# A change to a kernel

A Trainium2 kernel in raw Bass. Each change is traced through the code before it is run; then its result is given, and at the end why.

## The inputs

From the reference program:

~~~python
D_MODEL = 1024
BATCH = 1
SEQ = 512
DEPTH = 2
N_EVEN = (DEPTH + 1) // 2
N_ODD = DEPTH // 2
NORM_EPS = 1e-6
SSD_HEAD_DIM = 64
SSD_HEADS = 16
SSD_GROUPS = 2
SSD_HEADS_PER_GROUP = SSD_HEADS // SSD_GROUPS
SSD_STATE = 128
SSD_CHUNK = 128
CONV_WIDTH = 4
D_SSM = SSD_HEADS * SSD_HEAD_DIM
CONV_DIM = D_SSM + 2 * SSD_GROUPS * SSD_STATE
GLA_HEADS = 4
GLA_KEY_DIM = D_MODEL // 2
GLA_VAL_DIM = D_MODEL
GLA_HEAD_K = GLA_KEY_DIM // GLA_HEADS
GLA_HEAD_V = GLA_VAL_DIM // GLA_HEADS
GLA_GATE_RANK = 16
GLA_GATE_NORM = 16.0
GLA_CHUNK = 64
IN_SIZES = (D_SSM, CONV_DIM, SSD_HEADS, GLA_KEY_DIM, GLA_KEY_DIM, GLA_VAL_DIM, GLA_VAL_DIM, GLA_GATE_RANK)
IN_COLS = sum(IN_SIZES)
MIX_WIDTH = D_SSM + GLA_VAL_DIM
MLA_HEADS = 16
MLA_NOPE = 64
MLA_ROPE = 32
MLA_V = 64
MLA_Q_RANK = 384
MLA_KV_RANK = 256
ROPE_THETA = 10000.0
ATTN_BLOCK = 128
FFN_HIDDEN = -(-(8 * D_MODEL) // (3 * 256)) * 256
DEPTH_2 = 1
HG_HEADS = 8
HG_DK = 128
HG_DV = 128
HG_CHUNK = 64
RET_HEADS = 4
def setup_inputs(seed=0):
    out = dict(first_inputs(seed))
    for name, value in second_inputs(seed + 1).items():
        if name != "x":
            out[name + "_2"] = value
    return out
def setup_inputs(seed=0):
    import zlib
    import numpy as np
    out = dict(_drawn_inputs(seed))
    spreads = {}
    factors = {'ssd_norm': 2.933,
     'gla_norm': 3.985,
     'mix_norm_odd': 5.926,
     'q_lora_norm': 8.0,
     'kv_lora_norm': 6.973,
     'q_nope_norm': 8.0,
     'q_rope_norm': 8.0,
     'k_nope_norm': 8.0,
     'k_rope_norm': 8.0,
     'norm_mix_w_2': 3.226,
     'hg_norm_w_2': 24.043,
     'norm_ffn_w_2': 27.424,
     'final_norm_w_2': 7.752}
    for name, (base, spread) in spreads.items():
        noise = np.random.default_rng([zlib.crc32(name.encode()), seed]).standard_normal(out[name].shape)
        drawn = base * np.exp(spread * noise) if base else spread * noise
        out[name] = jnp.asarray(drawn.astype(out[name].dtype))
    for name, factor in factors.items():
        out[name] = (out[name] * factor).astype(out[name].dtype)
    return out
~~~

## The kernel

This version passes the check below. Parts that the changes do not touch are left out, as marked.

~~~python
import math
from contextlib import ExitStack, nullcontext
import numpy as np
import concourse.bass as bass
from concourse import mybir
F32 = mybir.dt.float32
F32R = mybir.dt.float32r
I32 = mybir.dt.int32
U32 = mybir.dt.uint32
BF16 = mybir.dt.bfloat16
ALU = mybir.AluOpType
ACT = mybir.ActivationFunctionType
AX = mybir.AxisListType
P = 128
T = 512
D = 1024
DT = D // P
NCH = T // P
# ... lines 19 to 25 left out
class Tally:
    def __init__(self, nc, ctx, name):
        self.sem = ctx.enter_context(nc.semaphore(name))
        self.base = 0
    def at(self, n):
        return self.base + n
    def close(self, n):
        self.base += n
class Chain:
    def __init__(self, tally, engine):
        self.tally, self.engine, self.n = tally, engine, 0
# ... lines 37 to 42 left out
def const_table():
# ... lines 44 to 60 left out
    out["iota"] = np.broadcast_to(s.astype(f), (P, P)).copy()
# ... lines 62 to 80 left out
    for h in range(16):
        sel[h, h * P:(h + 1) * P] = 1.0
    out["sel"] = sel
    return out
# ... lines 85 to 91 stand in the diff
    CONST_AT[_k] = (_at, _v.shape[1])
    _at += _v.shape[1]
CONST_W = _at
COL_AT, COL_W = {}, 0
# ... lines 96 to 102 left out
class Core:
    def __init__(self, nc, ctx, dram):
        self.nc, self.ctx, self.dram, self.n_tensors = nc, ctx, dram, 0
# ... lines 106 to 120 left out
        self.ps = ctx.enter_context(nc.psum_tensor("ps", [P, 8, T], F32))
        def tally(name):
            return Tally(nc, ctx, name)
# ... lines 124 to 137 left out
        self.summed = tally("summed")
# ... lines 139 to 163 left out
    def sb(self, ctx, name, shape, dt=F32):
        self.n_tensors += 1
        t = ctx.enter_context(self.nc.sbuf_tensor(f"{name}_{self.n_tensors}", shape, dt))
        self.place[t.name] = self.nc.sbuf_base - 4 * math.prod(shape[1:])
        return t
# ... lines 169 to 171 left out
    def tally(self, name):
        self.n_tallies += 1
        return self.spent.pop() if self.spent else Tally(self.nc, self.ctx, f"{name}_{self.n_tallies}")
    def spend(self, n, *tallies):
        for t in tallies:
            t.close(n)
        self.spent += tallies
# ... lines 179 to 181 left out
        at, n = CONST_AT[name]
# ... lines 183 to 186 left out
    at = CONST_AT["ident"][0]
# ... lines 188 to 191 left out
        at = slice(s * SLOT, s * SLOT + D)
# ... lines 193 to 251 left out
def root(c, act, width):
    rs = c.ps[:, RS, :]
    act.wait_ge(c.summed.sem, c.summed.at(1))
# ... lines 255 to 262 left out
class Input:
    def __init__(self, c, ctx, weight, sq=None, hi=None, lo=None):
# ... lines 265 to 296 left out
    def sum(self, pe):
        c = self.c
        pe.wait_ge(c.squares_added.sem, c.squares_added.at(DT - 1))
        pe.matmul(c.ps[:, RS, :], c.ones, c.r[:], start=True, stop=True).then_inc(c.summed.sem, 1)
    def root(self, act):
        c = self.c
        rs = c.ps[:, RS, :]
        act.wait_ge(c.summed.sem, c.summed.at(1))
# ... lines 305 to 349 left out
    at = slice(SLOT, SLOT + width)
# ... lines 351 to 354 left out
    at = slice(SLOT, SLOT + width)
# ... lines 356 to 359 left out
    def __init__(self, c, ctx, weight, width=D, whole=None, ends=None, halves=None):
# ... lines 361 to 450 left out
        at = slice(s * SLOT, s * SLOT + piece.shape[1])
# ... lines 452 to 459 left out
        at = slice(k * P, (k + 1) * P)
# ... lines 461 to 464 left out
        mm = pe.matmul(out, w_lo[:, k * P:(k + 1) * P], x_hi(k), start=False, stop=stop and k == n - 1)
# ... lines 466 to 476 left out
def linear_block(c, ctx, w, kt, nb, hi, lo, dst, add, src, then, beside, root_of, normal, more, extra=(), rest=0,
# ... lines 478 to 489 left out
    scaled, turned = scaled or takes, True
# ... lines 491 to 515 left out
    with opened(c, run) as block:
        @block.sync
        def _(sp):
            def one(i, r, q, m, s):
# ... lines 520 to 524 left out
                if extra and not head and m - loads < len(extra):
                    if m == loads:
                        sp.wait_ge(c.bank_free.sem, c.bank_free.at(2))
                    to, of, tally = extra[m - loads]
                    sp.dma_start(to, of).then_inc(tally.sem, 16)
            if head:
                for to, of, tally in extra:
                    sp.dma_start(to, of).then_inc(tally.sem, 16)
# ... lines 533 to 647 left out
        def _(pe):
# ... lines 649 to 702 left out
            if root_of:
# ... lines 704 to 706 left out
                pe.matmul(c.ps[:, RS, :], c.ones, sq[:, (nb - 1) % 4, :], start=False, stop=True).then_inc(c.summed.sem, 1)
# ... lines 708 to 967 left out
class FirstTiles:
# ... lines 969 to 973 left out
        self.made, self.cut = c.tally("first_normal"), c.tally("first_high")
# ... lines 975 to 982 left out
    def high(self, act, k):
        act.wait_ge(self.made.sem, self.made.at(k + 1))
        act.copy(self.hi(k), self.src(k)).then_inc(self.cut.sem, 1)
    def low(self, engine, k):
        engine.wait_ge(self.cut.sem, self.cut.at(k + 1))
# ... lines 988 to 995 left out
        at = slice(k * P, (k + 1) * P)
# ... lines 997 to 1007 left out
class Convolution:
# ... lines 1009 to 1014 left out
        self.summed, self.made, self.done = c.tally("conv_sum"), c.tally("conv_made"), c.tally("conv_silu")
# ... lines 1016 to 1025 left out
    def tile(self, dve, n):
# ... lines 1027 to 1030 left out
        else:
            dve.tensor_scalar(y, x[:, k, :], c.col("conv_w", 4 * k + 3), None, ALU.mult).then_inc(self.summed.sem, 1)
            self.sums += 1
        for back in range(1, 4):
            if back > 1 or n < self.EARLY:
                dve.wait_ge(self.summed.sem, self.summed.at(self.sums))
            ins = dve.scalar_tensor_tensor(y[:, back:T], x[:, k, 0:T - back], c.col("conv_w", 4 * k + 3 - back), y[:, back:T],
                                           ALU.mult, ALU.add)
            if back < 3:
                self.sums += 1
                ins.then_inc(self.summed.sem, 1)
# ... lines 1042 to 1065 left out
WID = 1280
class StateSpace:
    def __init__(self, c, ctx, small):
        self.c, self.small = c, small
        self.decay = c.sb(ctx, "decay", [P, NH, T])
# ... lines 1071 to 1075 left out
        tally = c.tally
# ... lines 1077 to 1086 left out
    def rows(self, ctx):
# ... lines 1088 to 1114 left out
    def keep_cb(self, dve, g):
        c = self.c
        dve.wait_ge(self.cb_made.sem, self.cb_made.at(g + 1))
        dve.tensor_tensor(self.cbm[:, g, :, :], c.ps[:, 4 + g, :].rearrange("p (j t) -> p j t", j=NCH),
                          c.tri.unsqueeze(1).broadcast_to([P, NCH, P]), ALU.mult).then_inc(self.cb_kept.sem, 1)
    def weights(self, dve, g, j):
        dve.wait_ge(self.cb_kept.sem, self.cb_kept.at(g + 1))
        dve.wait_ge(self.decay_made.sem, self.decay_made.at(2 * g + 2))
        to = self.decay[:, 8 * g:8 * g + 8, j * P:(j + 1) * P]
# ... lines 1124 to 1127 left out
    def sync(self, sp, m):
# ... lines 1129 to 1140 left out
        if m == 8:
            for odd in range(2):
                sp.dma_start(self.carried[64 * odd:64 * odd + 64, :, :],
                             d["acum"].rearrange("(k b) t -> k b t", b=2)[:, odd, P:T].unsqueeze(0)
                             .broadcast_to([64, DT, T - P])).then_inc(self.carried_loaded.sem, 16)
# ... lines 1146 to 1210 left out
def ssd(c, z, xbc, state, then, first, first_low, block):
# ... lines 1212 to 1215 left out
    with ExitStack() as ctx:
        tally = c.tally
        xdt = c.over(c.w_lo, "xdt", [P, NCH, D], F32)
        Bt = c.sb(ctx, "b_rows", [P, NG, CARRY, P])
        S = c.sb(ctx, "state", [P, NG, CARRY, T])
# ... lines 1221 to 1228 left out
        with nullcontext(block):
# ... lines 1230 to 1350 left out
            def _(pool):
                pool.sem_inc(c.lo_done.sem, 2)
                for n in range(2 * CARRY):
                    g, j = n // CARRY, n % CARRY
                    pool.wait_ge(x_kept.sem, x_kept.at(4 * g + j + 1))
                    pool.tensor_tensor(S[:, g, j, :].rearrange("p (h d) -> p h d", d=64),
                                       xdt[:, j, g * T:(g + 1) * T].rearrange("p (h d) -> p h d", d=64),
                                       state.to_end[:, j, 8 * g:8 * g + 8].unsqueeze(2).broadcast_to([P, 8, 64]),
# ... lines 1359 to 1370 left out
            def _(dve):
                def keep_x(n):
                    j, f = n % 4, n // 4
                    dve.wait_ge(x_turned.sem, x_turned.at(n + 1))
                    dve.tensor_tensor(xdt[:, j, f * T:(f + 1) * T].rearrange("p (h d) -> p h d", d=64),
                                      c.ps[:, 4 + n % 2, :].rearrange("p (h d) -> p h d", d=64),
                                      state.dtT[:, j, 8 * f:8 * f + 8].unsqueeze(2).broadcast_to([P, 8, 64]),
                                      ALU.mult).then_inc(x_kept.sem, 1)
                decayed = [0]
                def states(n):
                    g, j = n // CARRY, n % CARRY
                    dve.wait_ge(s_summed.sem, s_summed.at(n + 1))
                    if j:
                        dve.wait_ge(s_made.sem, s_made.at(n))
                        dve.tensor_tensor(S[:, g, j, :].rearrange("p (h d) -> p h d", d=64),
                                          S[:, g, j - 1, :].rearrange("p (h d) -> p h d", d=64),
                                          state.ends[:, j, 8 * g:8 * g + 8].unsqueeze(2).broadcast_to([P, 8, 64]), ALU.mult
# ... lines 1388 to 1475 left out
def forget_attention(c, q, k, F, v, out, roots, gate, masks, masks_loaded, fill, first, block):
    nc = c.nc
    H, LV, MASKED = 8, 7, 4
# ... lines 1479 to 1484 stand in the diff
        S = c.sb(ctx, "S", [P, 2, CARRY, P])
        sq = c.sb(ctx, "sq", [P, 2, T])
        tally = c.tally
# ... lines 1488 to 1493 stand in the diff
            tally("gated"))
        last_gated = tally("last_gated")
        def level(h, l):
            return 2 * MASKED * (h // 2) + 2 * l + h % 2 + 1
        def region(h, l):
            return 2 * (LV - MASKED) * (h // 2) + 2 * (l - MASKED) + h % 2 + 1
# ... lines 1500 to 1517 left out
        def cut(t, j):
            return t[:, j * P:(j + 1) * P]
        FILL = ((3, 3, 2, 3, 2, 3, 2, 3, 2, 3, 2, 3, 2, 3), (2, 2, 2, 1, 2, 2, 1, 2, 2, 1, 2, 2, 1, 2),
                (2, 2, 2, 1, 2, 2, 1, 2, 2, 1, 2, 2, 1, 2), (2, 1, 2, 1, 2, 1, 2, 1, 0, 0, 0, 0, 0, 0))
        TURN, STATE, OUT, SUM = [5] * (H - 1) + [3], [7] * (H - 1) + [4], [5] * (H - 1) + [6], [7] * (H - 1) + [2]
        with nullcontext(block):
            @block.sync
            def _(sp):
                fill.sync(sp)
            @block.tensor
# ... lines 1528 to 1551 stand in the diff
                        mm = pe.matmul(c.ps[rows, BASE[h % 2], right], k(h)[:, left], q(h)[:, right], start=True, stop=True)
                    mm.then_inc(region_done.sem, 1)
                def turn(h):
                    pe.wait_ge(moved.sem, moved.at(move(h, LV)))
                    if h == H - 1:
                        pe.wait_ge(c.bank_free.sem, c.bank_free.at(2 + fill.nb))
                    elif h:
                        pe.wait_ge(turn_kept.sem, turn_kept.at(h))
                        pe.wait_ge(o_free.sem, o_free.at(h // 2 * 2))
                    for j in range(CARRY):
                        mm = pe.transpose(cut(c.ps[:, TURN[h], :], j), cut(k(h), j), c.ident)
                    mm.then_inc(turned.sem, 1)
                def states(h):
                    pe.wait_ge(turn_kept.sem, turn_kept.at(h + 1))
# ... lines 1566 to 1569 left out
                    for j in range(CARRY):
                        mm = pe.matmul(cut(c.ps[:, STATE[h], :], j), cut(kendT[:, h % 2, :], j), cut(v(j), h), start=True, stop=True)
                    mm.then_inc(s_summed.sem, 1)
                def outputs(h):
                    pe.wait_ge(base_kept.sem, base_kept.at(h + 1))
# ... lines 1575 to 1577 left out
                    for j in range(NCH):
                        o = cut(c.ps[:, OUT[h], :], j)
                        mm = pe.matmul(o, cut(v(j), h), cut(A[:, h % 4, :], j), start=True, stop=j == 0)
                        if j:
                            mm = pe.matmul(o, S[:, h % 2, j - 1, :], cut(q(h), j), start=False, stop=True)
                    mm.then_inc(summed.sem, 1)
                def sum_squares(h):
                    if 0 < h < H - 1:
                        pe.wait_ge(sum_kept.sem, sum_kept.at(h))
                    pe.wait_ge(o_squared.sem, o_squared.at(h + 1))
                    pe.matmul(c.ps[:, SUM[h], :], c.ones, sq[:, h % 2, :], start=True, stop=True).then_inc(o_summed.sem, 1)
                pe.sem_inc(c.piece_free.sem, 2)
                diagonal(0)
                diagonal(1)
                for a in range(0, H, 2):
                    for l in range(LV):
# ... lines 1594 to 1597 left out
                        if a and l == 0:
                            turn(a - 2)
                            turn(a - 1)
                        if a and l in (1, 2):
# ... lines 1602 to 1613 stand in the diff
                states(H - 1)
                outputs(H - 2)
                outputs(H - 1)
                pe.wait_ge(kept.sem, kept.at(MASKED * H))
# ... lines 1618 to 1623 left out
            @block.scalar
            def _(act):
                def keep_turn(h):
                    act.wait_ge(turned.sem, turned.at(h + 1))
# ... lines 1628 to 1633 stand in the diff
                        act.wait_ge(o_summed.sem, o_summed.at(h - 1))
                    act.activation(sq[:, h % 2, :], c.ps[:, OUT[h], :], ACT.Square).then_inc(o_squared.sem, 1)
                    if h < H - 2:
                        act.copy(out(h), c.ps[:, OUT[h], :]).then_inc(o_free.sem, 1)
                def keep_sum(h):
                    act.wait_ge(o_summed.sem, o_summed.at(h + 1))
                    act.copy(k(h), c.ps[:, 7, :]).then_inc(sum_kept.sem, 1)
                def head_log(h, n):
                    act.wait_ge(sum_kept.sem, sum_kept.at(h + n))
                    act.activation(roots(h, n), roots(h, n), ACT.Ln, bias=c.eps[:], scale=1.0 / P).then_inc(o_log.sem, n)
                def head_root(h, n):
                    act.wait_ge(o_log.sem, o_log.at(h + n))
                    act.activation(roots(h, n), roots(h, n), ACT.Exp, scale=-0.5).then_inc(o_rstd.sem, n)
                def sum_log(h):
                    act.wait_ge(o_summed.sem, o_summed.at(h + 1))
                    act.activation(k(h), c.ps[:, SUM[h], :], ACT.Ln, bias=c.eps[:], scale=1.0 / P).then_inc(o_log.sem, 1)
                act.preload_act_table(ACT.Silu)
                fill.high(act, 2)
                fill.high(act, 3)
# ... lines 1653 to 1658 stand in the diff
                    if a == H - 4:
                        act.preload_act_table_set(LOG_AND_EXP)
                        head_log(0, H - 4)
                        head_root(0, H - 4)
# ... lines 1663 to 1667 left out
                        fill.high(act, fill.nb)
                        fill.high(act, fill.nb + 1)
                    outputs(a)
# ... lines 1671 to 1676 stand in the diff
                    else:
                        keep_sum(a)
                    keep_sum(a + 1)
# ... lines 1680 to 1700 left out
            def _(dve):
                dve.sem_inc(c.bank_free.sem, 2)
                def decay(h, l):
                    if l == 0:
                        dve.wait_ge(diag_done.sem, diag_done.at(h + 1))
                        dve.tensor_tensor(q(h), q(h), F(h, 1).rearrange("p h t -> p (h t)"), ALU.mult).then_inc(q_made.sem, 1)
                        return
                    w = 2 ** (l - 1)
                    if l == 1:
                        dve.wait_ge(q_made.sem, q_made.at(h + 1))
                    else:
                        dve.wait_ge(moved.sem, moved.at(move(h, l - 1)))
                        dve.wait_ge(grown.sem, grown.at(growth(h, l - 1)))
                    if l <= MASKED:
                        dve.wait_ge(level_done.sem, level_done.at(level(h, l - 1)))
                    else:
                        dve.wait_ge(region_done.sem, region_done.at(region(h, l - 1)))
                    both = key_and_query_halves(h, w)
                    dve.tensor_tensor(both, both, left_and_right_products(h, w), ALU.mult).then_inc(moved.sem, 1)
                def grow(a, l):
                    w = 2 ** (l - 1)
                    if l > 1:
# ... lines 1723 to 1744 stand in the diff
                    dve.wait_ge(s_summed.sem, s_summed.at(h + 1))
                    for j in range(CARRY):
                        n = CARRY * h + j
                        bank = cut(c.ps[:, STATE[h], :], j)
                        if j:
                            dve.wait_ge(s_made.sem, s_made.at(n))
                            dve.scalar_tensor_tensor(S[:, h % 2, j, :], S[:, h % 2, j - 1, :], dec[:, h, j:j + 1], bank,
                                                     ALU.mult, ALU.add).then_inc(s_made.sem, 1)
                        else:
                            dve.tensor_copy(S[:, h % 2, 0, :], bank).then_inc(s_made.sem, 1)
                def last_gate(h):
                    dve.wait_ge(fill.curved.sem, fill.curved.at(h + 1))
                    dve.wait_ge(o_squared.sem, o_squared.at(h + 1))
                    dve.tensor_tensor(out(h), c.ps[:, OUT[h], :], gate(h), ALU.mult).then_inc(last_gated.sem, 1)
                def normal(h):
                    if h < H - 2:
                        dve.wait_ge(gated.sem, gated.at(h + 1))
                    else:
                        dve.wait_ge(last_gated.sem, last_gated.at(h - H + 3))
# ... lines 1764 to 1772 stand in the diff
                                keep(h, l - 1)
                            decay(h, l)
                            if l == LV:
                                keep_base(h)
# ... lines 1777 to 1782 stand in the diff
                            fill.evict(dve, EVICT.index((a, l)))
                states(H - 2)
                states(H - 1)
# ... lines 1786 to 1802 left out
            @block.gpsimd
            def _(pool):
                def gated_head(h):
# ... lines 1806 to 1811 stand in the diff
                    fill.low(pool, m)
                gated_head(0)
                gated_head(1)
                fill.low(pool, 6)
                fill.low(pool, 7)
                gated_head(2)
                gated_head(3)
                gated_head(4)
# ... lines 1820 to 1827 stand in the diff
    c.spend((LV - MASKED) * H, region_done)
    c.spend(H * LV, moved)
    c.spend(H // 2 * LV, grown)
# ... lines 1831 to 1833 left out
class Decayed:
    def __init__(self, c, ctx, early, q, k, B):
# ... lines 1836 to 1838 left out
        self.A = c.sb(ctx, "scores", [P, 2, T])
        self.later = c.sb(ctx, "later", [P, P], I32)
# ... lines 1841 to 1843 left out
        tally = c.tally
        self.spread, self.grown, self.shrunk, self.gains_left, self.gains = (
            tally("spread"), tally("grown"), tally("shrunk"), tally("gains_left"), tally("gains"))
        self.decayed, self.carried, self.zeroed = tally("decayed"), tally("carried"), tally("zeroed")
# ... lines 1848 to 1853 left out
    def vector(self, dve):
        B4 = self.B[:].rearrange("p h (j w) -> p h j w", w=P)
        mid = self.middles()
        def spread(h):
# ... lines 1858 to 1860 left out
            dve.tensor_tensor(self.E[:, h % 2, 0, :].rearrange("p (n w) -> p n w", w=64), b,
                              b[:, :, 31:32].broadcast_to([P, 8, 64]), ALU.subtract).then_inc(self.spread.sem, 1)
        def decay(h):
            q, k = self.q(h), self.k(h)
            dve.wait_ge(self.grown.sem, self.grown.at(h + 1))
            dve.scalar_tensor_tensor(q, q, 128.0 ** -0.5, self.E[:, h % 2, 1, :], ALU.mult, ALU.mult).then_inc(self.decayed.sem, 1)
            dve.wait_ge(self.shrunk.sem, self.shrunk.at(h + 1))
            dve.tensor_tensor(k, k, self.E[:, h % 2, 0, :], ALU.mult).then_inc(self.decayed.sem, 1)
        spread(0)
        spread(1)
        dve.tensor_tensor(self.gain[:, 0, :, :].rearrange("p h (j x) -> p h j x", x=2),
                          B4[:, :, :, P - 1].unsqueeze(3).broadcast_to([P, 4, NCH, 2]),
                          mid.rearrange("p h (j x) -> p h j x", x=2), ALU.subtract).then_inc(self.gains_left.sem, 1)
        dve.tensor_tensor(self.gain[:, 1, :, 0:4], mid[:, :, 1:8:2], mid[:, :, 0:8:2], ALU.subtract).then_inc(self.gains_left.sem, 1)
        dve.memset(self.A[:], 0.0).then_inc(self.zeroed.sem, 1)
        dve.tensor_copy(self.later[:], self.c.tri).then_inc(self.zeroed.sem, 1)
        for h in range(4):
            decay(h)
            if h + 2 < 4:
                spread(h + 2)
    def carry(self, dve):
        for h in range(4):
            def by(to, of, gain):
                n = gain.shape[1]
                dve.tensor_tensor(to.rearrange("p (n w) -> p n w", w=64), of, gain.unsqueeze(2).broadcast_to([P, n, 64]),
# ... lines 1886 to 1911 left out
    def close(self):
        self.c.spend(4, self.spread, self.grown, self.shrunk, self.gains)
        self.c.spend(2, self.gains_left, self.zeroed)
        self.c.spend(8, self.decayed)
        self.c.spend(12, self.carried)
def direct_attention(c, x, v, out, gate, roots, fill, first, block):
    nc = c.nc
    H, W = 4, 2 * P
    with ExitStack() as ctx:
        kendT = c.sb(ctx, "kendT", [P, 2, T])
        S = c.sb(ctx, "S", [P, 2, 3, W])
        sq = c.sb(ctx, "sq", [P, 2, T])
        tally = c.tally
        scored, kept, turned, turn_kept = tally("scored"), tally("kept"), tally("turned"), tally("turn_kept")
        s_summed, s_made, summed, o_free = tally("s_summed"), tally("s_made"), tally("summed"), tally("o_free")
        o_squared, o_summed, sum_kept, o_log, o_rstd, gated = (
            tally("o_squared"), tally("o_summed"), tally("sum_kept"), tally("o_log"), tally("o_rstd"), tally("gated"))
        last_gated = tally("last_gated")
        FILL = ((7, 3, 4, 0), (6, 3, 8, 5), (6, 3, 6, 5), (0, 0, 0, 0))
        STATE, SUM = [(3, 3, 3)] * (H - 1) + [(3, 2, 7)], (7, 7, 4, 7)
        with nullcontext(block):
# ... lines 1933 to 1936 left out
            def _(pe):
                def cut(t, j):
                    return t[:, j * P:(j + 1) * P]
                def scores(h):
                    if h:
                        pe.wait_ge(kept.sem, kept.at(2 * h))
                    q, k = x.q(h), x.k(h)
                    for n in range(8):
                        rows, at = slice(64 * (n % 2), 64 * (n % 2) + 64), slice(64 * n, 64 * n + 64)
                        pe.matmul(c.ps[rows, 0, at], k[:, at], q[:, at], start=True, stop=True)
# ... lines 1947 to 1950 left out
                def turn(h):
                    if h:
                        pe.wait_ge(turn_kept.sem, turn_kept.at(h))
                    for j in range(CARRY):
                        mm = pe.transpose(cut(c.ps[:, 2, :], j), cut(x.kend(h), j), c.ident)
                    mm.then_inc(turned.sem, 1)
                def states(h, parts):
                    pe.wait_ge(turn_kept.sem, turn_kept.at(h + 1))
# ... lines 1959 to 1967 left out
                def outputs(h):
                    pe.wait_ge(kept.sem, kept.at(2 * h + 2))
# ... lines 1970 to 1980 left out
                    mm.then_inc(summed.sem, 1)
                def sum_squares(h):
# ... lines 1983 to 1986 left out
                    for y in range(2):
                        pe.wait_ge(o_squared.sem, o_squared.at(2 * h + y + 1))
                        mm = pe.matmul(c.ps[:, SUM[h], :], c.ones, sq[:, y, :], start=y == 0, stop=y == 1)
                    mm.then_inc(o_summed.sem, 1)
# ... lines 1991 to 1994 left out
                for h in range(H):
# ... lines 1996 to 2004 left out
                    if h == H - 1:
                        sum_squares(H - 2)
                        pe.wait_ge(kept.sem, kept.at(2 * H))
# ... lines 2008 to 2022 left out
            def _(act):
                def keep_turn(h):
                    act.wait_ge(turned.sem, turned.at(h + 1))
                    if h >= 2:
                        act.wait_ge(s_summed.sem, s_summed.at(CARRY * (h - 1)))
                    act.copy(kendT[:, h % 2, 0:CARRY * P], c.ps[:, 2, 0:CARRY * P]).then_inc(turn_kept.sem, 1)
                def outputs(h):
                    act.wait_ge(summed.sem, summed.at(h + 1))
                    if h:
                        act.wait_ge(o_summed.sem, o_summed.at(h))
                    for y in range(2):
                        act.activation(sq[:, y, :], c.ps[:, 5 + y, :], ACT.Square).then_inc(o_squared.sem, 1)
                    for y in range(2 if h < H - 1 else 0):
                        act.copy(out(2 * h + y), c.ps[:, 5 + y, :]).then_inc(o_free.sem, 1)
                def keep_sum(h):
                    act.wait_ge(o_summed.sem, o_summed.at(h + 1))
                    act.copy(x.k(h), c.ps[:, 7, :]).then_inc(sum_kept.sem, 1)
                def head_log(h, n):
                    act.wait_ge(sum_kept.sem, sum_kept.at(h + n))
                    act.activation(roots(h, n), roots(h, n), ACT.Ln, bias=c.eps[:], scale=1.0 / W).then_inc(o_log.sem, n)
                def head_root(h, n):
                    act.wait_ge(o_log.sem, o_log.at(h + n))
                    act.activation(roots(h, n), roots(h, n), ACT.Exp, scale=-0.5).then_inc(o_rstd.sem, n)
                def sum_log(h):
                    act.wait_ge(o_summed.sem, o_summed.at(h + 1))
                    act.activation(x.k(h), c.ps[:, SUM[h], :], ACT.Ln, bias=c.eps[:], scale=1.0 / W).then_inc(o_log.sem, 1)
# ... lines 2049 to 2091 left out
            def _(dve):
                dve.sem_inc(c.bank_free.sem, 2)
                def keep(h):
                    dve.wait_ge(scored.sem, scored.at(h + 1))
                    if h >= 2:
                        dve.wait_ge(summed.sem, summed.at(h - 1))
# ... lines 2098 to 2100 left out
                    dve.copy_predicated(chunks(x.A, up), x.later[up, :].unsqueeze(1).broadcast_to([64, NCH, P]),
                                        scored_bank(up)).then_inc(kept.sem, 1)
                    dve.copy_predicated(chunks(x.A, down)[:, :, 64:P],
                                        x.later[down, 64:P].unsqueeze(1).broadcast_to([64, NCH, 64]),
                                        scored_bank(down)[:, :, 64:P]).then_inc(kept.sem, 1)
                def states(h):
                    for j in range(CARRY):
                        n = CARRY * h + j
                        dve.wait_ge(s_summed.sem, s_summed.at(n + 1))
                        if h >= 2 and j == 0:
                            dve.wait_ge(summed.sem, summed.at(h - 1))
                        bank = c.ps[:, STATE[h][j], 0:W]
# ... lines 2113 to 2116 left out
                        else:
                            dve.tensor_copy(S[:, h % 2, 0, :], bank).then_inc(s_made.sem, 1)
                def normal(k):
# ... lines 2120 to 2123 left out
                    dve.wait_ge(o_rstd.sem, o_rstd.at(k // 2 + 1))
                    first.normal(dve, k)
                def last_gates():
                    for y in range(2):
                        t = 2 * (H - 1) + y
                        dve.wait_ge(fill.curved.sem, fill.curved.at(t + 1))
                        dve.wait_ge(o_squared.sem, o_squared.at(t + 1))
# ... lines 2131 to 2181 left out
class GatedGates:
# ... lines 2183 to 2189 left out
        self.summed, self.magnitude, self.exponential = c.tally("gk_summed"), c.tally("gk_abs"), c.tally("gk_exp")
# ... lines 2191 to 2198 left out
    def tensor(self, pe, i):
        c = self.c
        if i == 1:
            pe.wait_ge(self.w2_loaded.sem, self.w2_loaded.at(16))
            for m in range(4):
                pe.matmul(c.ps[:, 2 + m, :], self.w2[32:48, m * P:(m + 1) * P], self.small[32:48, :],
                          start=True, stop=True).then_inc(self.summed.sem, 1)
    def scalar(self, act, m):
# ... lines 2207 to 2209 left out
        if 3 <= m < 7:
            k = m - 3
            act.wait_ge(self.summed.sem, self.summed.at(k + 1))
# ... lines 2213 to 2487 left out
def latent_attention(c, then, q, oq, x_in, run):
# ... lines 2489 to 2496 left out
    with ExitStack() as ctx:
        tally = c.tally
        mats_loaded, trig_loaded = tally("mats_loaded"), tally("trig_loaded")
        made, kept, odd_kept, tiles_read = tally("made"), tally("kept"), tally("odd_kept"), tally("tiles_read")
# ... lines 2501 to 2509 left out
        scored, masked, max_made, exp_done = tally("scored"), tally("masked"), tally("max_made"), tally("exp_done")
        turned, turn_kept, weighed = tally("turned"), tally("turn_kept"), tally("weighed")
# ... lines 2512 to 2537 left out
        with nullcontext(run) as block:
# ... lines 2539 to 2589 left out
            def _(pe):
# ... lines 2591 to 2607 left out
                def keys(i):
# ... lines 2609 to 2611 left out
                    if i < 2 or i >= 4:
                        pe.wait_ge(kept.sem, kept_at(4 + i if i < 2 else 2 + i))
# ... lines 2614 to 2628 left out
                def query(h):
# ... lines 2630 to 2634 left out
                    pe.wait_ge(kept.sem, kept_at(10 + h))
# ... lines 2636 to 2648 left out
                def value(x):
# ... lines 2650 to 2652 left out
                    pe.wait_ge(kept.sem, kept_at(26 + x))
# ... lines 2654 to 2659 left out
                def score(n):
                    h, i = items[n]
                    if n < 3:
                        pe.wait_ge(kept.sem, kept_at(34 + n))
# ... lines 2664 to 2672 left out
                def turn(n):
                    i = items[n][1]
                    if n == 0:
                        pe.wait_ge(kept.sem, kept_at(37))
# ... lines 2677 to 2679 left out
                    if n >= 2:
                        pe.wait_ge(turn_kept.sem, turn_kept.at(n - 1))
                    for j in range(i + 1):
                        mm = pe.transpose(c.ps[:, 3 + n % 2, j * P:(j + 1) * P], probs[n % 3][:, j * P:(j + 1) * P], c.ident)
                    mm.then_inc(turned.sem, 1)
                def weigh(k, blocks):
                    pe.wait_ge(turn_kept.sem, turn_kept.at(8 * k + 2 * BLOCKS.index(blocks[-1]) + 2))
# ... lines 2687 to 2781 left out
            def _(act):
# ... lines 2783 to 2790 left out
                def latent_square(k):
                    act.wait_ge(kept.sem, kept_at(k))
# ... lines 2793 to 2816 left out
                def query_square(h):
                    act.wait_ge(kept.sem, kept_at(14 + h))
# ... lines 2819 to 2830 left out
                def exp(n):
                    i = items[n][1]
                    act.wait_ge(max_made.sem, max_made.at(n + 1))
                    if n >= 3:
                        act.wait_ge(turned.sem, turned.at(n - 2))
# ... lines 2836 to 2839 left out
                def keep_turn(n):
                    i = items[n][1]
                    act.wait_ge(turned.sem, turned.at(n + 1))
                    if n >= 16 and n % 8 == 0:
                        act.wait_ge(weighed.sem, weighed.at(n // 8 - 1))
                    act.copy(turned_item(n)[:, 0:(i + 1) * P], c.ps[:, 3 + n % 2, 0:(i + 1) * P]).then_inc(turn_kept.sem, 1)
# ... lines 2846 to 2904 left out
            def _(dve):
                ch = Chain(c.dve_chain, dve)
                def keep(x, dst, bank):
                    dve.wait_ge(made.sem, made.at(x + 1))
                    dve.tensor_copy(dst, c.ps[:, bank, :]).then_inc(kept.sem, 1)
                def keep_latent(x):
                    dve.wait_ge(made.sem, made.at(x + 1))
                    dve.tensor_tensor(lat[:, x, :], c.ps[:, x % 2, :], c.r[:], ALU.mult).then_inc(kept.sem, 1)
                def latent_norm(k):
                    name, col, g = (("kv_lora_norm", 0, 0), ("kv_lora_norm", 1, 0), ("k_rope_norm", 0, 1),
                                    ("q_lora_norm", 0, 2), ("q_lora_norm", 1, 2), ("q_lora_norm", 2, 2))[k]
                    dve.wait_ge(kept.sem, kept_at(k))
# ... lines 2917 to 2922 left out
                def keep_keys(i):
                    dve.wait_ge(k_squared.sem, k_squared.at(i + 1))
                    dve.tensor_copy(key[0:64, 2 * i, :], c.ps[0:64, i % 4, :]).then_inc(kept.sem, 1)
                def norm_keys(i):
                    dve.wait_ge(kept.sem, kept_at(6 + i))
# ... lines 2928 to 2934 left out
                def keep_query(h):
                    dve.wait_ge(made.sem, made.at(15 + h))
                    dve.tensor_tensor(q[:, h, :], c.ps[:, h % 4, :], trigs[:, h % 2, :], ALU.mult
                                      ).then_inc(kept.sem, 1)
                def norm_query(h):
                    dve.wait_ge(kept.sem, kept_at(14 + h))
# ... lines 2941 to 2946 left out
                def top(n):
# ... lines 2948 to 2950 left out
                    dve.tensor_tensor(block_, block_, mat["future"], ALU.add).then_inc(masked.sem, 1)
                    dve.wait_ge(masked.sem, masked.at(n + 1))
# ... lines 2953 to 3090 left out
class Rotary:
# ... lines 3092 to 3095 left out
        self.decay = c.sb(ctx, "gammas", [P, 4, T])
        self.tmp = c.sb(ctx, "rotary", [P, 2, T])
        self.trig_loaded, self.decay_loaded = c.tally("trig_loaded"), c.tally("gammas_loaded")
        self.by_sin, self.by_cos, self.turned = c.tally("by_sin"), c.tally("by_cos"), c.tally("turned")
# ... lines 3100 to 3104 left out
    def rest(self, dve):
        self.turn(dve, range(4, 8))
        dve.wait_ge(self.turned.sem, self.turned.at(16))
    def turn(self, dve, pairs):
        tmp = self.tmp
        for n in pairs:
            x1, x2 = self.qk(2 * n), self.qk(2 * n + 1)
            if n:
                dve.wait_ge(self.turned.sem, self.turned.at(2 * n))
# ... lines 3114 to 3119 left out
            dve.tensor_tensor(x1, x1, tmp[:, 1, :], ALU.subtract).then_inc(self.turned.sem, 1)
            dve.tensor_tensor(x2, x2, tmp[:, 0, :], ALU.add).then_inc(self.turned.sem, 1)
# ... lines 3122 to 3125 left out
def retention(c, qk, v, out, rotary, then):
    dec = rotary.decay
    with ExitStack() as ctx:
        A = c.sb(ctx, "scores", [P, 2, WID])
# ... lines 3130 to 3175 left out
class GatedNorm:
# ... lines 3177 to 3180 left out
        self.gated, self.summed, self.log, self.rstd = c.tally("gated"), c.tally("summed"), c.tally("log"), c.tally("rstd")
# ... lines 3182 to 3188 left out
    def roots(self, act, groups):
        c = self.c
        act.preload_act_table_set(LOG_AND_EXP)
        for g in groups:
            act.wait_ge(self.summed.sem, self.summed.at(g + 1))
# ... lines 3194 to 3232 left out
    def tensor(self, pe, i):
        c = self.c
        for g in {4: (0, 1), 8: (2, 3)}.get(i, ()):
            pe.wait_ge(self.added.sem, self.added.at(3 * g + 3))
            pe.matmul(self.rs(4 * g), c.ones, self.sums[:, g, :], start=True, stop=True).then_inc(self.summed.sem, 1)
# ... lines 3238 to 3264 left out
    def close(self):
        self.c.spend(16, self.silu, self.squared, self.gated, self.made, self.high_made, self.low_made)
        self.c.spend(12, self.added)
        self.c.spend(4, self.summed, self.log, self.rstd)
# ... lines 3269 to 3307 left out
def mix2(c, x_in, block, joint):
    d = c.dram
    hh, hl = (lambda k: c.h_hi[:, k, :]), (lambda k: c.h_lo[:, k, :])
    with ExitStack() as outer:
        y_hg = c.sb(outer, "y_hg", [P, DT, T])
        v = y_hg[:].rearrange("p (j a) t -> p j (a t)", j=NCH)
# ... lines 3314 to 3320 stand in the diff
            with ExitStack() as inner:
                F = c.sb(inner, "forget", [P, 8, T])
                with ExitStack() as gates:
# ... lines 3324 to 3341 left out
                forget_attention(c, lambda h: q[:, h, :], lambda h: f[:, h, :], lambda h, n: F[:, h:h + n, :], lambda j: v[:, j, :],
                                 lambda h: q[:, h, :], lambda h, n: f[:, h:h + n, :].rearrange("p h t -> p (h t)"),
                                 lambda h: g[:, h, :], masks, masks_loaded, fill, first, block)
                c.spend(16, masks_loaded)
# ... lines 3346 to 3394 left out
        ch, tally = self.ch, self.ch.tally
# ... lines 3396 to 3423 left out
PIECE_AT = (0, 2 * D, D, 3 * D)
# ... lines 3425 to 3433 left out
def peer_stream(c, hh, hl, out, x_in, run, block):
    nc, d = c.nc, c.dram
    w = d["w_peer_q"]
    with ExitStack() as ctx:
        tally = c.tally
# ... lines 3439 to 3510 left out
        rows = c.xT[:].rearrange("p (r s) t -> p r (s t)", r=4)
# ... lines 3512 to 3527 left out
        with run:
            @block.sync
            def _(sp):
# ... lines 3531 to 3567 left out
                sp.wait_ge(c.summed.sem, c.summed.at(1))
# ... lines 3569 to 3823 left out
            def _(pe):
                pe.sem_inc(c.mm_done.sem, 4)
                def project_raw(m):
                    to, at = c.ps[:, m % 2, :], [slice(PIECE_AT[m] + k * P, PIECE_AT[m] + (k + 1) * P) for k in range(DT)]
# ... lines 3828 to 3839 left out
                def project(m, i, x0=0, first=False):
                    to = c.ps[:, i % 2, 0:T - x0]
# ... lines 3842 to 3870 left out
                def turn_h(half):
                    for k in range(4):
                        to = c.ps[:, 6 + half, k * P:(k + 1) * P]
# ... lines 3874 to 3879 left out
                def gates(g):
# ... lines 3881 to 3884 left out
                    for s in range(SUB):
                        to = c.ps[:, 3 + r, s * P:(s + 1) * P]
# ... lines 3887 to 3963 left out
            def _(dve):
# ... lines 3965 to 3980 left out
                def best_pairs(h, t0):
                    two = slice(t0, t0 + 2)
                    for i0, i1, wide, at in PAIR_ROWS:
                        shape = [P, 2, i1 - i0, wide]
                        made = dve.tensor_tensor(
# ... lines 3986 to 4271 left out
~~~

## The check

Each version is built for the chip and then run in the instruction-level simulator with its race detector on. The run must end, and the outputs must be finite and agree with the reference within bounds. A version can fail by a data race, a semaphore race, a deadlock, NaN or inf, wrong values, a read of memory that it has not written, or a refusal by the build. The simulator fills memory that was never written with NaN and refuses most reads of bytes that still belong to an earlier tile.

## Change 1, to the kernel above

~~~diff
--- before.py
+++ after.py
@@ -85,7 +85,9 @@
 def level_masks():
     s, t = np.arange(P)[:, None], np.arange(P)[None, :]
     level = lambda w: (s // (2 * w) == t // (2 * w)) & (s % (2 * w) < w) & (t % (2 * w) >= w)
-    m = [level(w) for w in (1, 2, 4, 8)] + [(s == t) | level(16) | level(32) | level(64)]
+    base = level(16) | level(32) | level(64)
+    s, t = s % 32, t % 32
+    m = [level(w) for w in (1, 2, 4, 8)] + [base, s == t]
     return np.concatenate(m, axis=1).astype(np.int32)
 CONST_AT, _at = {}, 0
 for _k, _v in const_table().items():
@@ -1479,6 +1481,7 @@
     BASE = (2, 6)
     with ExitStack() as ctx:
         A = c.sb(ctx, "scores", [P, 4, T])
+        near = c.sb(ctx, "near_scores", [P, 4, P])
         G = c.sb(ctx, "gate_products", [P, 2, T])
         dec = c.sb(ctx, "chunk_decay", [P, H, NCH])
         kendT = c.sb(ctx, "kendT", [P, 2, CARRY * P])
@@ -1488,6 +1491,7 @@
         zeroed, diag_done, q_made, level_done, region_done = (
             tally("zeroed"), tally("diag_done"), tally("q_made"), tally("level_done"), tally("region_done"))
         moved, grown, kept, base_kept = tally("moved"), tally("grown"), tally("kept"), tally("base_kept")
+        near_placed, diag_kept = tally("near_placed"), tally("diag_kept")
         turned, turn_kept, s_summed, s_made = tally("turned"), tally("turn_kept"), tally("s_summed"), tally("s_made")
         summed, o_squared, o_free, o_summed, sum_kept, o_log, o_rstd, gated = (
             tally("summed"), tally("o_squared"), tally("o_free"), tally("o_summed"), tally("sum_kept"), tally("o_log"), tally("o_rstd"),
@@ -1528,24 +1532,30 @@
             def _(pe):
                 def diagonal(h):
                     if h >= 2:
-                        pe.wait_ge(base_kept.sem, base_kept.at(h - 1))
-                    for j in range(NCH):
-                        mm = pe.matmul(cut(c.ps[:, BASE[h % 2], :], j), cut(k(h), j), cut(q(h), j), start=True, stop=True)
+                        pe.wait_ge(kept.sem, kept.at(level(h - 2, 0)))
+                    for b in range(T // 32):
+                        rows, at = slice(32 * b % P, 32 * b % P + 32), slice(32 * b, 32 * b + 32)
+                        to = b // 4 * 32
+                        mm = pe.matmul(c.ps[rows, h % 2, to:to + 32], k(h)[:, at], q(h)[:, at], start=True, stop=True)
                     mm.then_inc(diag_done.sem, 1)
                 def scores(h, l):
                     w = 2 ** l
                     if l == 0:
                         pe.wait_ge(q_made.sem, q_made.at(h + 1))
+                        pe.wait_ge(diag_kept.sem, diag_kept.at(h + 1))
                     else:
                         pe.wait_ge(moved.sem, moved.at(move(h, l)))
                     if l < MASKED:
-                        n = level(h, l) - 1
-                        if n >= 2:
-                            pe.wait_ge(kept.sem, kept.at(n - 1))
-                        for j in range(NCH):
-                            mm = pe.matmul(cut(c.ps[:, n % 2, :], j), cut(k(h), j), cut(q(h), j), start=True, stop=True)
+                        if h >= 2 and l:
+                            pe.wait_ge(kept.sem, kept.at(level(h - 2, l)))
+                        for b in range(T // 32):
+                            rows, at = slice(32 * b % P, 32 * b % P + 32), slice(32 * b, 32 * b + 32)
+                            to = l * P + b // 4 * 32
+                            mm = pe.matmul(c.ps[rows, h % 2, to:to + 32], k(h)[:, at], q(h)[:, at], start=True, stop=True)
                         mm.then_inc(level_done.sem, 1)
                         return
+                    if l == MASKED and h >= 2:
+                        pe.wait_ge(base_kept.sem, base_kept.at(h - 1))
                     for b in range(T // (2 * w)):
                         left, right = slice(2 * w * b, 2 * w * b + w), slice(2 * w * b + w, 2 * w * (b + 1))
                         rows = slice(2 * w * b % P, 2 * w * b % P + w)
@@ -1602,12 +1612,11 @@
                             states(a + l - 3)
                         if a and l in (3, 4):
                             outputs(a + l - 5)
+                        if a + 2 < H and l in (3, 4):
+                            diagonal(a + l - 1)
                         late = 0 if a == H - 2 else 1
                         if a and l in (4 + late, 5 + late):
                             sum_squares(a + l - 6 - late)
-                    if a + 2 < H:
-                        diagonal(a + 2)
-                        diagonal(a + 3)
                 turn(H - 2)
                 turn(H - 1)
                 states(H - 2)
@@ -1628,6 +1637,16 @@
                     if h >= 2:
                         act.wait_ge(s_summed.sem, s_summed.at(h - 1))
                     act.copy(kendT[:, h % 2, :], c.ps[:, TURN[h], 0:CARRY * P]).then_inc(turn_kept.sem, 1)
+                def place_near(h):
+                    act.wait_ge(kept.sem, kept.at(level(h, MASKED - 1)))
+                    if h < 4:
+                        act.wait_ge(zeroed.sem, zeroed.at(2))
+                    else:
+                        act.wait_ge(summed.sem, summed.at(h - 3))
+                    for r in range(0, P, 32):
+                        placed = act.copy(A[r:r + 32, h % 4, :].rearrange("p (n t) -> p n t", t=P)[:, :, r:r + 32],
+                                          near[r:r + 32, h % 4, :].rearrange("p (n t) -> p n t", t=32))
+                    placed.then_inc(near_placed.sem, 1)
                 def outputs(h):
                     act.wait_ge(summed.sem, summed.at(h + 1))
                     if h >= 2:
@@ -1653,6 +1672,8 @@
                 fill.silu_evicted(act, 0)
                 fill.high(act, 4)
                 fill.silu_evicted(act, 1)
+                place_near(0)
+                place_near(1)
                 for a in range(0, H - 2, 2):
                     keep_turn(a)
                     keep_turn(a + 1)
@@ -1671,6 +1692,8 @@
                     if a == H - 4:
                         keep_sum(a)
                     outputs(a + 1)
+                    place_near(a + 2)
+                    place_near(a + 3)
                     if a == H - 4:
                         fill.silu_evicted(act, 7)
                         act.preload_act_table_set(LOG_AND_EXP)
@@ -1723,22 +1746,24 @@
                         dve.wait_ge(grown.sem, grown.at(growth(a, l - 1)))
                     by = products(a, w, 2).rearrange("p h (n x) -> p h n x", x=2)
                     dve.tensor_tensor(products(a, 2 * w, 2), by[:, :, :, 0], by[:, :, :, 1], ALU.mult).then_inc(grown.sem, 1)
+                def keep_diagonal(h):
+                    dve.wait_ge(diag_done.sem, diag_done.at(h + 1))
+                    if h < 2:
+                        dve.wait_ge(zeroed.sem, zeroed.at(2))
+                        dve.wait_ge(masks_loaded.sem, masks_loaded.at(16))
+                    if h >= 4:
+                        dve.wait_ge(near_placed.sem, near_placed.at(h - 3))
+                    dve.copy_predicated(near[:, h % 4, :], cut(masks, MASKED + 1), c.ps[:, h % 2, 0:P]).then_inc(diag_kept.sem, 1)
                 def keep(h, l):
                     n = level(h, l) - 1
                     dve.wait_ge(level_done.sem, level_done.at(n + 1))
-                    if n < 4:
-                        dve.wait_ge(zeroed.sem, zeroed.at(1))
-                        dve.wait_ge(masks_loaded.sem, masks_loaded.at(16))
-                    if l == 0 and h >= 4:
-                        dve.wait_ge(summed.sem, summed.at(h - 3))
-                    masked(h, l, n % 2).then_inc(kept.sem, 1)
+                    dve.copy_predicated(near[:, h % 4, :], cut(masks, l), cut(c.ps[:, h % 2, :], l)).then_inc(kept.sem, 1)
                 def keep_base(h):
                     dve.wait_ge(region_done.sem, region_done.at(region(h, LV - 1)))
-                    masked(h, MASKED, BASE[h % 2]).then_inc(base_kept.sem, 1)
-                def masked(h, l, bank):
-                    return dve.copy_predicated(A[:, h % 4, :].rearrange("p (n t) -> p n t", t=P),
-                                               cut(masks, l).unsqueeze(1).broadcast_to([P, NCH, P]),
-                                               c.ps[:, bank, :].rearrange("p (n t) -> p n t", t=P))
+                    dve.wait_ge(near_placed.sem, near_placed.at(h + 1))
+                    dve.copy_predicated(A[:, h % 4, :].rearrange("p (n t) -> p n t", t=P),
+                                        cut(masks, MASKED).unsqueeze(1).broadcast_to([P, NCH, P]),
+                                        c.ps[:, BASE[h % 2], :].rearrange("p (n t) -> p n t", t=P)).then_inc(base_kept.sem, 1)
                 def states(h):
                     if h >= 2:
                         dve.wait_ge(summed.sem, summed.at(h - 1))
@@ -1764,9 +1789,10 @@
                     dve.wait_ge(o_rstd.sem, o_rstd.at(h + 1))
                     first.normal(dve, h)
                 EVICT = ((0, 3), (0, 5), (0, 7), (2, 4), (2, 7), (4, 4), (4, 7), (6, 4))
+                for h in (0, 1):
+                    decay(h, 0)
+                    keep_diagonal(h)
                 for a in range(0, H, 2):
-                    decay(a, 0)
-                    decay(a + 1, 0)
                     for l in range(1, LV + 1):
                         for h in (a, a + 1):
                             if l <= MASKED:
@@ -1777,6 +1803,9 @@
                             if (h, l) == (H - 2, LV - 1):
                                 normal(0)
                         grow(a, l)
+                        if a + 2 < H and l in (5, 6):
+                            keep_diagonal(a + l - 3)
+                            decay(a + l - 3, 0)
                         if a and l in (2, 3):
                             states(a + l - 4)
                         if (a, l) in EVICT:
@@ -1806,6 +1835,7 @@
                     pool.wait_ge(o_free.sem, o_free.at(h + 1))
                     pool.wait_ge(fill.curved.sem, fill.curved.at(h + 1))
                     pool.tensor_tensor(out(h), out(h), gate(h), ALU.mult).then_inc(gated.sem, 1)
+                pool.memset(near[:], 0.0).then_inc(zeroed.sem, 1)
                 pool.memset(A[:], 0.0).then_inc(zeroed.sem, 1)
                 fill.low(pool, 1)
                 for m in range(2, 6):
@@ -1820,8 +1850,8 @@
                 gated_head(5)
                 pool.wait_ge(base_kept.sem, base_kept.at(H))
                 fill.low_both(pool)
-    c.spend(1, zeroed)
-    c.spend(H, diag_done, q_made, base_kept, turned, turn_kept, summed, o_squared, o_summed, o_log, o_rstd)
+    c.spend(2, zeroed)
+    c.spend(H, near_placed, diag_kept, diag_done, q_made, base_kept, turned, turn_kept, summed, o_squared, o_summed, o_log, o_rstd)
     c.spend(H - 2, sum_kept, o_free, gated)
     c.spend(2, last_gated)
     c.spend(H * MASKED, level_done, kept)
@@ -3314,7 +3344,7 @@
         with ExitStack() as ctx:
             proj = c.sb(ctx, "proj_hg", [P, 24, T])
             q, f, g = proj[:, 0:8, :], proj[:, 8:16, :], proj[:, 16:24, :]
-            masks = c.sb(ctx, "level_masks", [P, 5 * P], I32)
+            masks = c.sb(ctx, "level_masks", [P, 6 * P], I32)
             masks_loaded = c.tally("masks_loaded")
             linear(c, d["w_hg"], DT, 16, hh, hl, proj, then=first_pieces_tokens(d["w_hg_v"]), takes=x_in,
                    loads=[(masks[:], d["level_masks"], masks_loaded)], run=block, head=False, tail=False, tokens_next=True)
~~~

### Trace

1. Hunks in order.
- `level_masks`: six masks. Mask 4 loses the diagonal; masks 0..3 and the new mask 5 use `s % 32`, `t % 32`.
- New SBUF `near` [P,4,P]; new tallies `near_placed`, `diag_kept`.
- PE `diagonal`: 32×32 matmuls into bank `h % 2`, columns 0..127, waiting on `kept`.
- PE `scores`, l<4: 32×32 matmuls into bank `h % 2`, columns `l*P`..; new waits on `diag_kept`, `kept`, and at `l == MASKED` on `base_kept`.
- PE order: `diagonal(a+2)` after l=3, `diagonal(a+3)` after l=4.
- ACT `place_near`: copies `near` into `A`; called before the loop and after `outputs(a+1)`.
- DVE: `keep_diagonal` is new, `keep` writes `near`, `keep_base` waits `near_placed`; `decay(h,0)` moves.
- Pool memsets `near`; spends; `masks` grows to 6P.

2. Numbering. `level(h,l) = 8*(h//2)+2l+h%2+1`. For pair a=0, `kept` counts keep(0,0)=1, keep(1,0)=2, keep(0,1)=3, keep(1,1)=4, up to keep(1,3)=8. DVE runs `keep(h,l-1)` and then `decay(h,l)` for l≤4. The lines of the PE loop that call `scores` (1594 to 1597) are left out. The spends (32 for `level_done` and `kept`, 8 for the new tallies, 2 for `zeroed`) match the increments.

3. PSUM rule. The Trainium skill, page "PSUM — Partial Sum Buffer", states that two engines on one bank × quadrant collide even at disjoint columns, and that the guard must be by bank, not by address. Every new matmul group writes rows `32*b % P`, so all four quadrants, and every `keep` reads all 128 partitions. Before the change, a level matmul waited `kept.at(n - 1)`, the previous reader of bank `n % 2`.

4. Does scores(0,1) overlap keep(0,0) on bank 0? `if h >= 2 and l` gives no `kept` wait for h<2. What remains is `pe.wait_ge(moved.sem, moved.at(move(h, l)))`. `moved` is incremented by decay(0,1), issued on DVE after keep(0,0). keep(0,0) reads columns 0..127 and scores(0,1) writes 128..255 of the same bank. No semaphore of keep(0,0) is awaited by PE. The only link is that decay(0,1) follows keep(0,0) in the vector queue. The same page calls the VectorE queue strict FIFO, and the Trainium skill, page "VectorE: DVE Perf Modes", says the next op starts after the pipe empties, while warning that this is no visibility fence for writes. Here only the PSUM read of keep must be over when a later op completes, which in-order streaming gives. The link is an in-order completion, not a direct wait: weak, but it closes. The same pattern holds for (h,l) against keep(h,l-1) throughout.

5. scores(h,0) overwrites columns 0..127 that `keep_diagonal(h)` reads: `diag_kept.at(h + 1)` closes it. `q_made.at(h+1)` orders it after the q scaling, which itself waits `diag_done.at(h + 1)`.

6. diagonal(2), issued on PE after scores(0,3) and scores(1,3). It writes bank 0, columns 0..127, and waits `kept.at(level(0,0))` = 1, which is keep(0,0), long done. The pending reader of bank 0 is keep(0,3): it waits `level_done.at(7)`, raised by scores(0,3), and reads columns 384..511 of bank 0. What lies on PE between scores(0,3) and diagonal(2)? scores(1,3) waits move(1,3), from decay(1,3), which precedes keep(0,3) on DVE. For a=0 the `if a` calls are skipped. So nothing printed makes diagonal(2) wait for keep(0,3). Timing: scores(0,3) ends and DVE may start keep(0,3); PE runs 16 small matmuls of scores(1,3) on bank 1, then 16 on bank 0. PE write and DVE read of bank 0, all quadrants, stand unordered. The left-out lines 1594 to 1597 hold the score calls and probably filler matmuls; no wait on `kept` at 7 is printed. This is a bank conflict with disjoint addresses.

7. diagonal(3), after l=4 on bank 1. The pending reader is keep(1,3). scores(1,4) waits move(1,4), from decay(1,4), issued after keep(1,3). This one has the in-order link of step 4, unlike diagonal(2).

8. The middle pair a=2: outputs(0) precedes diagonal(4) at l=3; its waits (`base_kept.at(1)` and unprinted ones) concern heads 0 and 1. diagonal(4) waits `kept.at(9)` only, while keep(2,3) is count 15. The gap repeats. For a=4, diagonal(6) waits 17 against 23. For a=6 no diagonal is issued.

9. scores(2,l), 1 ≤ l < 4, waits `kept.at(level(0,l))`, the reader of the same columns. The author guards by address throughout, which matches the gap in step 6. scores(2,0) waits `diag_kept.at(3)`, which follows keep(0,3) on DVE.

10. Deadlock? DVE `keep_diagonal(2)` at l=5 needs diagonal(2), issued at PE l=3, available. `keep_diagonal(4)` at a=2, l=5 needs `near_placed.at(1)`, done before the ACT loop. `keep_base(2)` needs place_near(2), after ACT outputs(1), which needs PE outputs(1) at a=2, l=4, and `kept.at(15)` from DVE l=4; none needs DVE l=7 of a=2. place_near(4) waits `summed.at(1)`. place_near(0) precedes keep_turn(0) and needs only `kept.at(7)`. The fill evictions EVICT (0,3) come before it on DVE; the order of `silu_evicted(act, 1)` at (0,5) delays place_near(0), needed only at DVE l=7. No cycle appears.

11. `near` and `A`. `near` is zeroed by Pool; `zeroed.at(2)` is awaited by `keep_diagonal` for h<2, and heads 2 and 3 follow on DVE. The DVE writes to one `near` slot touch disjoint masked elements but the same access pattern, with no wait between `keep_diagonal(h)` and keep(h,0) on DVE directly; the chain `diag_kept` → scores(h,0) → `level_done` orders those two. keep(h,0) to keep(h,1) rests on queue order through `moved`. Reuse at h≥4 is guarded by `near_placed.at(h - 3)`. place_near writes A after `summed.at(h - 3)`, and `keep_base` after `near_placed.at(h + 1)`.

12. Values. Packed block b sits at rows `32*(b%4)`, columns `32*(b//4)`. Masks mod 32 fit every block; level(8) spans 16, inside 32. place_near maps chunk n, rows r, to A columns `n*128+r`..+32. level(16) entries lie inside the 32-block, are zero in `near`, and are written afterwards by `keep_base`. BASE bank now holds only region products; the base mask selects exactly those, while the read pattern covers the whole bank, bytes of `c.ps` that earlier linear layers used. Output partitions 0/32/64/96 are legal column tiles; K=128 keeps one row tile. Growth is 2 KiB plus 512 B per partition; the total cannot be formed.

13. Weighing. Arithmetic and counts hold, and no deadlock shows. The fault is step 6: diagonal(a+2) writes bank 0 with only `kept.at(level(h - 2, 0))` while keep(a,3) reads that bank, unordered on every schedule by the printed lines. Step 4 leans on queue order as well and could be flagged too. The columns are disjoint, so a pass is possible if the detector judges by address; the check counts bank conflicts, so a data race is the forecast.

Verdict before the run: it fails with a data race (chance of passing: 36 in 100).

### Result

The version failed with a data race.

~~~text
PsumBankConflict: PSUM bank conflict (core 0): PE WRITE(ps) and the earlier DVE READ(ps) both use PSUM bank 0, partitions 0-31, and nothing orders them: the earlier instruction is DVE instruction #940 and engine PE is only synchronized with DVE instructions through #937.
Prior Instruction I-11454 : DVE CopyPredicated wait:S[level_done_157]>=7 out=[dt.float32@near_scores_86_set:[[512, 128], [1, 128]]] in=[dt.int32@level_masks_80_set+384:[[768, 128], [1, 128]], dt.float32@ps_set+384:[[4096, 128], [1, 128]]]  update:S[kept_161]++1
Current Instruction I-10025 :  PE Matmult wait:S[kept_161]>=1 out=[dt.float32@ps_set:[[4096, 32], [1, 32]]] in=[dt.float32@proj_hg_79_set+1024:[[12288, 128], [1, 32]], dt.float32@proj_hg_79_set+5120:[[12288, 128], [1, 32]]] start_tensor_calc=True stop_tensor_calc=True tile_size=(128, 32) tile_position=(0, 0) 
~~~

## Trying a fix

Step 6 found it: the PE Matmult with `kept` >= 1 is `diagonal(2)`, and DVE #940, with `level_done` >= 7, is `keep(0, 3)` reading bank 0. Steps 7 and 8 cover the other heads; waiting for the last reader, level `MASKED - 1`, mends all.

~~~diff
--- before.py
+++ after.py
@@ -1533,5 +1533,5 @@
                 def diagonal(h):
                     if h >= 2:
-                        pe.wait_ge(kept.sem, kept.at(level(h - 2, 0)))
+                        pe.wait_ge(kept.sem, kept.at(level(h - 2, MASKED - 1)))
                     for b in range(T // 32):
                         rows, at = slice(32 * b % P, 32 * b % P + 32), slice(32 * b, 32 * b + 32)
~~~

`diagonal(2)` now waits for `kept` 7, and heads 4 and 6 for 15 and 23, so the last read of the bank is over. No cycle appears: `scores(a, 4)`, next on PE, already needs `decay(a, 4)`, which DVE issues after `keep(a, 3)`. No count or space changes. What remains is a later fault that the first one hid, in `place_near`, the base banks or left-out lines. Chance of passing: 83 in 100.

The patched version passed the check.

The pass confirms the cause, and the line cures the fault. It forbids the overlap of each even-head `diagonal` with that last read, as the bank rule demands, and so also puts it after the vector work queued before `keep(a, 3)`, such as `grow(a, 3)`; for odd heads it likely adds no order, by step 7. "`scores(a, 4)`, next on PE" rests on left-out lines, so it is likely rather than shown. The patched version was not run on a chip.

## Why change 1 failed

The rule is that of step 3, from the Trainium skill, page "PSUM — Partial Sum Buffer": the guard goes by bank × quadrant, so disjoint columns do not help. Before the change, `diagonal` wrote `BASE[h % 2]` after `base_kept.at(h - 1)`, which counts that bank's reader. A chip is exposed too: that page reports `PSUM_COLLISION`, status 1004 and mostly wrong reads when the accesses overlap.

The trace in hindsight. Step 6 decided it, and the counts of step 8 hold. One detail of step 10 is incomplete: place_near(0) needs not only `kept.at(7)` but also `zeroed.at(2)`, which `keep_diagonal(0)` has already awaited by then. Step 9's "throughout" goes too far: the new wait at `l == MASKED` on `base_kept.at(h - 1)` guards the whole base bank.

Step 6 rested on left-out PE lines, guessed as "probably filler matmuls"; the message shows that they held no covering wait. Step 12 assumed earlier writes to the BASE banks.

The result settles step 13's doubt: for two engines' accesses to PSUM the detector judges by bank × quadrant, not address. Step 4's queue-order link through `moved` stands unchanged in the patched version, so the simulator accepts it; that says nothing of the chip.

To carry over. When a change packs several matmul groups into one PSUM bank or moves one, check that each write is ordered, by its own wait or through others, against every access by another engine to that bank × quadrant, not just against the readers of the same columns.
